# A change to a kernel

A Trainium2 kernel in raw Bass. Each change is traced through the code before it is run; then its result is given, and at the end why.

## The inputs

From the reference program:

~~~python
D_MODEL = 1024
BATCH = 1
SEQ = 256
DEPTH = 1
DEC_BATCH = 8
DEC_SEQ = 4
PAST_LEN = 2048
PAGE_SIZE = 128
D_MIX = D_MODEL
S5_WIDTH = D_MIX // 4
S5_GROUP = 16
S5_GROUPS = S5_WIDTH // S5_GROUP
S5_STATE = 64
RG_WIDTH = D_MIX // 4
RG_BLOCKS = 8
RG_BLOCK = RG_WIDTH // RG_BLOCKS
RG_CONV = 4
RG_C = 8.0
ML_WIDTH = D_MIX // 2
ML_HEADS = 4
ML_DK = ML_WIDTH // ML_HEADS
ML_DV = ML_WIDTH // ML_HEADS
ML_CHUNK = 64
N_EXPERTS = 32
TOP_K = 4
D_FF = D_MODEL
SWIGLU_LIMIT = 7.0
SWIGLU_ALPHA = 1.702
MOE_BLOCK = 128
EPS = 1e-5
IN_SIZES = (S5_WIDTH, RG_WIDTH, RG_WIDTH, ML_WIDTH, ML_WIDTH, ML_WIDTH, ML_WIDTH, ML_HEADS, ML_HEADS)
N_IN = sum(IN_SIZES)
IN_SPLITS = tuple(int(s) for s in np.cumsum(IN_SIZES)[:-1])
kernel_name = "hybrid_s5_rglru_mlstm_moe_step"
F32 = jnp.float32
~~~

The reference program's inputs, by name, type and shape:

~~~text
x_prompt: float32 [1, 256, 1024]
x_sample: float32 [8, 4, 1024]
state_s5_re: float32 [1, 8, 16, 64]
state_s5_im: float32 [1, 8, 16, 64]
state_rg_h: float32 [1, 8, 256]
state_rg_conv: float32 [1, 8, 3, 256]
state_ml_c: float32 [1, 8, 4, 128, 128]
state_ml_n: float32 [1, 8, 4, 128]
state_ml_m: float32 [1, 8, 4]
norm1_g: float32 [1, 1024]
w_in: float32 [1, 1024, 2824]
s5_lambda_re: float32 [1, 16, 64]
s5_lambda_im: float32 [1, 16, 64]
s5_log_step: float32 [1, 16]
s5_b_re: float32 [1, 16, 64, 16]
s5_b_im: float32 [1, 16, 64, 16]
s5_c_re: float32 [1, 16, 16, 64]
s5_c_im: float32 [1, 16, 16, 64]
s5_d: float32 [1, 256]
s5_glu_w: float32 [1, 256, 256]
s5_glu_b: float32 [1, 256]
rg_conv_w: float32 [1, 4, 256]
rg_conv_b: float32 [1, 256]
rg_wa: float32 [1, 8, 32, 32]
rg_ba: float32 [1, 256]
rg_wx: float32 [1, 8, 32, 32]
rg_bx: float32 [1, 256]
rg_lambda: float32 [1, 256]
ml_gate_bias: float32 [1, 8]
ml_norm_g: float32 [1, 512]
w_out: float32 [1, 1024, 1024]
norm2_g: float32 [1, 1024]
router_w: float32 [1, 1024, 32]
router_b: float32 [1, 32]
exp_w1: float32 [1, 32, 1024, 2048]
exp_b1: float32 [1, 32, 2048]
exp_w2: float32 [1, 32, 1024, 1024]
exp_b2: float32 [1, 32, 1024]
final_norm_g: float32 [1024]
~~~

## The kernel

This version passes the check below. Parts that the changes do not touch are left out, as marked.

~~~python
from contextlib import ExitStack
import math
import concourse.bass as bass
from concourse import mybir
ALU = mybir.AluOpType
ACT = mybir.ActivationFunctionType
AX = mybir.AxisListType
F32 = mybir.dt.float32
BF16 = mybir.dt.bfloat16
I32 = mybir.dt.int32
U32 = mybir.dt.uint32
D = 1024
KD = D // 128
TP, NB, NT = 256, 8, 4
TS = NB * NT
T = TP + TS
TILES = [(0, 128), (128, 128), (256, 32)]
# ... lines 18 to 21 left out
NE, TOPK, FF = 32, 4, 1024
NPAIR = NE // 2
SLOTS = 64
# ... lines 25 to 89 left out
def spread(v, axis, n):
    shape = list(v.shape)
    shape[axis] = n
    return v.broadcast_to(shape)
def build_program(nc, a, o):
    ctx = ExitStack()
    with ctx:
        def sb(name, shape, dt=F32):
            return ctx.enter_context(nc.sbuf_tensor(name, shape, dt))
# ... lines 99 to 101 left out
        x1 = sb("x1", [128, 3, D])
        bsplit = sb("bsplit", [128, 3 * D], BF16)
        ident = sb("ident", [128, 128])
        upper = sb("upper", [128, 128], BF16)
        ident_bf = sb("ident_bf", [128, 128], BF16)
# ... lines 107 to 112 left out
        st2 = sb("st2", [128, 16])
        g2c = sb("g2c", [128, 2, KD])
        psum = ctx.enter_context(nc.psum_tensor("psum", [128, 8, 512], F32))
# ... lines 116 to 127 left out
        def ms(name, shape, dt=F32):
            return mx.enter_context(nc.sbuf_tensor(name, shape, dt))
# ... lines 130 to 196 left out
        rb = [x1[:].rearrange("p i n -> p (i n)"), 0]
# ... lines 198 to 209 left out
        rb[1] = 3 * D - (T + 10 * 128)
# ... lines 211 to 221 left out
        y_out = acts[:].rearrange("p (i n) -> p i n", i=3)
        rb = [acts[:], 0]
        gact, sg1, uact = (carve(rb, [128, 2, 512]) for _ in range(3))
        g2b, gfb = sb("g2b", [128, D]), sb("gfb", [128, D])
# ... lines 226 to 230 left out
        gts = sb("gts", [128, 3, NE])
        mskb = sb("mskb", [128, 3, NE], BF16)
        slot = sb("slot", [128, NPAIR + 1, 3, 2])
        sgate = sb("sgate", [128, NPAIR + 1, 3, 2])
# ... lines 235 to 237 left out
        sgt = sb("sgt", [128, T])
        S = sb("S", [128, 2, 3, 2, SLOTS])
        SG = sb("SG", [128, 3, 2, SLOTS])
        yb = sb("yb", [128, 2, 512])
        part2 = sb("part2", [128, D], BF16)
        logit_parts = yb[:, 1, 256:384 + TS]
        chosen_ = yb[:].rearrange("p x n -> p (x n)")[:, 3 * TOPK * NE:6 * TOPK * NE]
        def halves_of(tile_):
            v = tile_.bitcast(BF16)
            return v[:, 0:D], v[:, D:2 * D]
        g2_halves, row_halves = halves_of(g2b[:]), [halves_of(xn[:, i, :]) for i in range(3)]
        parts0 = (g2_halves[0], row_halves[2][0], row_halves[0][1])
        parts1 = (g2_halves[1], row_halves[2][1], row_halves[0][0])
        parted = yb[:].bitcast(BF16).rearrange("p x (y n) -> p (x y) n", y=2)
        aT_bf = aT[:].rearrange("p c n -> p (c n)").bitcast(BF16)
# ... lines 253 to 260 stand in the diff
            return v.rearrange("p (k j s) -> p k s j", k=2, s=2)
        def chunks(part):
            return part.rearrange("p (k s j) -> p k s j", k=2, s=2)
        Sb = S[:].rearrange("p u i x s -> p (u i x s)").bitcast(BF16)[:, 0:2 * 3 * 2 * SLOTS].rearrange(
            "p (u i x s) -> p u i x s", u=2, i=3, x=2)
        sems = {}
        def sem(name):
            if name not in sems:
                sems[name] = ctx.enter_context(nc.semaphore(name))
            return sems[name]
# ... lines 271 to 283 left out
        def bank(name):
            return psum[:, FILLS[name][0], :]
# ... lines 286 to 299 left out
        def spare_half(x, up):
            return gfb[:] if x and up else acts[:, 1024 * (x + 2 * up):1024 * (x + 2 * up) + 1024]
        def w_in_cols(c0_, n):
            return a["w_in"][0][:, c0_:c0_ + n].rearrange("(k p) n -> p k n", p=128)
        def slot_view(s, n):
            return ring[:, s, 0:KD * n].rearrange("p (k n) -> p k n", k=KD)
        WCH = [(U0, 512), (GR0, 512), (1024, 512), (1536, 512), (2048, 512), (2560, 256)]
# ... lines 307 to 314 stand in the diff
            s = il if opening and il < SPARE else (il - 1) % DEPTH
            return s, (ring[:, s, :] if s < 6 else ring_b[:, s - 6, :])
        def slot_filled(il, opening=False):
            s = step_slot(il, opening)[0]
            return sem(f"step_loaded{s}"), 16 if opening and il < SPARE else 16 * ((il - 1) // DEPTH) + 16
        VECTORS = [(name, a[name][0].rearrange("(k p) -> k p", p=128)) for name in
# ... lines 321 to 327 left out
        def _(sp):
# ... lines 329 to 362 left out
            for c in range(6):
                if c == 1:
                    sp.wait_ge(sem("wgate_zero"), 1)
                    sp.dma_start(wgate[:, :, 0:2 * H], w_in_cols(GI0, 2 * H)).then_inc(sem("wgate_loaded"), 16)
                    for x, name in enumerate(("s5_b_re", "s5_b_im")):
                        for gg in range(2):
                            sp.dma_start(b_in[64 * gg:64 * gg + 64, x], a[name][0].rearrange("(j g) p c -> g p j c", g=2)[gg]).then_inc(sem("b_loaded"), 16)
                    for x, name in enumerate(("s5_c_re", "s5_c_im")):
                        for tt in range(2):
                            sp.dma_start(c_in[:, 2 * x + tt, :], a[name][0, 8 * tt:8 * tt + 8].rearrange("g c p -> (g c) p")).then_inc(sem("c_loaded"), 16)
                    for x, name in enumerate(("state_s5_re", "state_s5_im")):
# ... lines 374 to 377 left out
                    sp.dma_start(gb[:], spread(a["ml_gate_bias"][0:1, :], 0, 128)).then_inc(sem("gb_loaded"), 16)
# ... lines 379 to 418 left out
            sp.dma_start(x1[:, 0:2, :], a["x_prompt"][0].rearrange("(i p) n -> p i n", p=128)).then_inc(sem("x1_loaded"), 16)
            sp.dma_start(x1[0:TS, 2, :], a["x_sample"].rearrange("b t n -> (b t) n")).then_inc(sem("x1_loaded"), 16)
# ... lines 421 to 429 left out
            sp.dma_start(rbias[:], spread(a["router_b"][0:1, :], 0, 128)).then_inc(sem("router_loaded"), 16)
# ... lines 431 to 437 left out
            stored = 16 * 10
# ... lines 439 to 458 left out
            with sp.Fori(1, NPAIR // 2 - 1) as q:
                load_pairs(q, q * (2 * STEPS))
            load_pairs(NPAIR // 2 - 1, (NPAIR // 2 - 1) * (2 * STEPS), last=True)
            sp.dma_start(gfb[:], spread(a["final_norm_g"].rearrange("(a n) -> a n", a=1), 0, 128)).then_inc(sem("gf_loaded"), 16)
            def store_rows(n):
                for i in range(2):
# ... lines 465 to 471 stand in the diff
                    with sp.If(most > r * SLOTS):
                        load_pairs(0, r * (NPAIR * STEPS), first=True)
                        with sp.Fori(1, NPAIR // 2 - 1) as q:
                            load_pairs(q, r * (NPAIR * STEPS) + q * (2 * STEPS))
                        load_pairs(NPAIR // 2 - 1, r * (NPAIR * STEPS) + (NPAIR // 2 - 1) * (2 * STEPS), last=True)
                store_rows(3)
                sp.wait_ge(sem("stored"), stored + 96)
            sp.wait_ge(sem("stored"), stored + 48)
        @block.gpsimd
        def _(pool):
# ... lines 482 to 490 left out
            po(g.memset(ident[:], 0.0))
            po(g.affine_select(out=ident[:], in_=ident[:], compare_op=ALU.not_equal, fill=1.0, base=0,
# ... lines 493 to 501 left out
            po(g.memset(ident_bf[:], 0.0))
            po(g.affine_select(out=ident_bf[:], in_=ident_bf[:], compare_op=ALU.not_equal, fill=1.0, base=0,
# ... lines 504 to 515 left out
            po(g.tensor_copy(sel3[:], spread(part_sums[0:96, 0:H].unsqueeze(2), 2, 128)))
            po(g.tensor_copy(selh3[:], spread(part_sums[0:96, 0:H].unsqueeze(2), 2, TS)), "sel3_ready")
# ... lines 518 to 527 left out
            for x in range(3):
                po(g.iota(selid[32 * x:32 * x + 32, :], pattern=[[-2, NPAIR + 1]], base=0, channel_multiplier=1,
# ... lines 530 to 582 left out
        def _(act):
            A = nc.scalar.activation
            def copy_out(name, out, view, scale=1.0, signal=None):
                await_fill(act, name)
                nc.scalar.activation(out, view, ACT.Copy, scale=scale).then_inc(drained[FILLS[name][0]], 1)
# ... lines 588 to 591 left out
            A(nst[:, 12:13], nst[:, 8:9], ACT.Sqrt).then_inc(says_now("table_loaded"), 1)
            for i, (t0, n) in enumerate(TILES):
                act.wait_ge(sem(f"x_loaded{i}"), 16)
                A(x1[0:n, i, :], xn[0:n, i, :], ACT.Square, accum_out=nst[0:n, i:i + 1]).then_inc(says_now("ms_ready"), 1)
                act.wait_ge(*at("ms_ready", i + 1))
                A(nst[:, 4 + i:5 + i], nst[:, i:i + 1], ACT.Sqrt, scale=1.0 / D, bias=nst[:, 8:9]).then_inc(says_now("root_ready"), 1)
# ... lines 598 to 613 left out
            A(g_exp[:, 12:14], rsm[:, 0:2], ACT.Exp, scale=-1.0).then_inc(says_now("act_rg"), 1)
# ... lines 615 to 640 left out
            A(g_exp[:, 0:12], g_exp[:, 0:12], ACT.Exp, scale=-1.0).then_inc(says_now("gate_exp"), 1)
# ... lines 642 to 646 left out
            A(wC[:, 2:4, :], bank("ct")[:, 256:512].rearrange("p (x n) -> p x n", x=2), ACT.Copy, scale=-1.0).then_inc(drained[FILLS["ct"][0]], 1)
# ... lines 648 to 652 left out
            A(mixT[:, 0:2, :], gate[:], ACT.Square, scale=math.sqrt(0.044715)).then_inc(says_now("gate_sq"), 1)
            bias_piece(2)
            def decay(j):
                if j >= 6:
                    act.wait_ge(*at("s5_scanned", j - 5))
                A(decays[j % 6], seg[:], ACT.Copy, scale=sm[:, 5, j:j + 1]).then_inc(says_now("decay_ready"), 1)
# ... lines 659 to 663 left out
            for x in range(2):
                await_fill(act, f"r{x}")
                A(rr[:, x, :], bank(f"r{x}")[:, 0:T], ACT.Sigmoid, bias=vec("rg_ba", x)).then_inc(drained[FILLS[f"r{x}"][0]], 1)
            for x in range(2):
                await_fill(act, f"i{x}")
                A(ri[:, x, :], bank(f"i{x}")[:, 0:T], ACT.Sigmoid, bias=vec("rg_bx", x)).then_inc(drained[FILLS[f"i{x}"][0]], 1)
# ... lines 670 to 674 left out
            A(rows[32:32 + H, :], gsm[0:H, 7, :], ACT.Exp, scale=-1.0).then_inc(says_now("gate_rows_exp"), 1)
# ... lines 676 to 678 left out
            for x in range(2):
                b, f = FILLS[f"r{x}"]
                act.wait_ge(drained[b], f + 1)
                A(rt[:, x, :], rr[:, x, :], ACT.Tanh, scale=rsm[:, 4 + x:5 + x]).then_inc(says_now("rg_tanh"), 1)
            act.wait_ge(*at("rg_tanh", 2))
            for x in range(2):
                A(rr[:, x, :], rr[:, x, :], ACT.Exp, scale=rsm[:, 6 + x:7 + x]).then_inc(says_now("rg_a"), 1)
            act.wait_ge(*at("rg_a", 2))
            A(mixT[:, 2:4, :], rr[:], ACT.Square).then_inc(says_now("rg_sq"), 1)
            act.wait_ge(*at("gate_poly", 1))
            A(mixT[:, 0:2, :], mixT[:, 0:2, :], ACT.Tanh, scale=math.sqrt(2.0 / math.pi)).then_inc(says_now("gate_tanh"), 1)
# ... lines 690 to 692 left out
            A(rt[:], rt[:], ACT.Sqrt).then_inc(says_now("rg_root"), 1)
# ... lines 694 to 722 left out
            act.sem_inc(drained[FILLS["rows"][0]], 1)
            act.wait_ge(*at("table_ready", 2))
            act.wait_ge(*fill_ended("q1"))
            A(qm[:], spread(seg[:].unsqueeze(1), 1, H), ACT.Copy, scale=0.0).then_inc(says_now("qm_zero"), 1)
            act.wait_ge(*at("ind_ready", 1))
            A(wsm[:], wsm[:], ACT.Copy, scale=rtok[:, 2, 2:3]).then_inc(says_now("wsm_ready"), 1)
            def probabilities(h):
                await_fill(act, f"mb{h}")
                A(E[:, h, 0:256], bank(f"mb{h}")[:, 0:256], ACT.Exp, scale=-1.0, bias=rtok[:, 0, h:h + 1]).then_inc(sem("act_self"), 1)
                A(E[:, h, 256:384], bank(f"mb{h}")[:, 256:384], ACT.Exp, scale=-1.0, bias=rtok[:, 1, h:h + 1]).then_inc(
                    drained[FILLS[f"mb{h}"][0]], 1)
                copy_out(f"st{h}", stS[:, h, :], bank(f"st{h}")[:, 0:384])
            def s5_tanh(x):
                act.wait_ge(*at("s5_poly", x + 1))
                A(rt[:, x, :], rt[:, x, :], ACT.Tanh, scale=math.sqrt(2.0 / math.pi)).then_inc(says_now("s5_tanh"), 1)
# ... lines 738 to 753 left out
            A(E2, bank("smp")[:, 0:TS], ACT.Exp, scale=-1.0, bias=rtok[:, 2, 0:1]).then_inc(sem("act_self"), 1)
# ... lines 755 to 757 left out
            for i in range(2):
                await_fill(act, f"kt{i}")
                for h in range(H):
                    A(kw[:, i, h, :], bank(f"kt{i}")[:, 128 * h:128 * h + 128], ACT.Copy, scale=rtok[:, i, 64 + h:65 + h]).then_inc(
                        says_now("kw_ready"), 1)
                act.wait_ge(*at("kw_ready", 4 * i + 4))
                act.sem_inc(drained[FILLS[f"kt{i}"][0]], 1)
# ... lines 765 to 768 left out
            for n in range(NB):
                A(vw[:, n, :], v2, ACT.Copy, scale=wsm[:, n:n + 1]).then_inc(says_now("vw_ready"), 1)
            s5_tanh(0)
            for i in range(2):
                for hh in range(2):
                    name, r0 = f"nu{i}{hh}", 4 * i + 2 * hh
                    await_fill(act, name)
                    for x in range(2):
                        if r0 + x:
                            act.wait_ge(*at("nsq_ready", r0 + x))
                        A(squares, bank(name)[:, 129 * x:129 * x + 128], ACT.Square,
                          accum_out=rsm[:, 16 + r0 + x:17 + r0 + x]).then_inc(says_now("nsq_ready"), 1)
# ... lines 781 to 786 left out
            act.sem_inc(drained[FILLS["rgT"][0]], 1)
            act.dma_start(o[4][0, 0].rearrange("(a x n) -> a x n", a=1, x=2), stage[0:1, 1:3, :]).then_inc(sem("stored"), 16)
            act.dma_start(o[11][0].rearrange("b (x n) -> b x n", x=2), stage[1:9, 1:3, :]).then_inc(sem("stored"), 16)
            act.dma_start(o[5][0, 0].rearrange("t (x n) -> t x n", x=2), stage[0:3, 3:5, :]).then_inc(sem("stored"), 16)
            act.dma_start(o[12][0].rearrange("b t (x n) -> (b t) x n", x=2), stage[3:27, 3:5, :]).then_inc(sem("stored"), 16)
# ... lines 792 to 794 left out
            act.sem_inc(drained[FILLS["s5T"][0]], 1)
# ... lines 796 to 798 left out
            A(squares, bank("nu2")[:, 0:128], ACT.Square, accum_out=rsm[:, 24:25]).then_inc(says_now("nsq_ready"), 1)
            copy_out("nu2", nuS[:, 8, :], bank("nu2")[:, 0:129])
            act.wait_ge(*at("nvar_ready", 1))
            A(rsm[:, 32:41], rsm[:, 32:41], ACT.Sqrt).then_inc(says_now("nroot_ready"), 1)
# ... lines 803 to 809 left out
            for h in range(H):
                await_fill(act, f"yT{h}")
                A(mixT[:, 4 + h, 0:TP], bank(f"yT{h}")[:, 0:TP], ACT.Copy, scale=vec("ml_norm_g", h)).then_inc(drained[FILLS[f"yT{h}"][0]], 1)
# ... lines 813 to 816 left out
            for x in range(2):
                await_fill(act, f"glu{x}")
                A(ri[:, x, :], bank(f"glu{x}")[:, 0:T], ACT.Sigmoid, bias=vec("s5_glu_b", x), scale=0.5).then_inc(
# ... lines 820 to 822 left out
            for x in range(2):
                src = stage[:, 5 + x, :]
                act.dma_start(o[2 + x][0, 0].rearrange("(j g) p -> j (g p)", g=2), src[0:J5, :]).then_inc(sem("stored"), 16)
                act.dma_start(o[9 + x][0].rearrange("b (j g) p -> (b j) (g p)", g=2), src[J5:9 * J5, :]).then_inc(sem("stored"), 16)
# ... lines 827 to 829 left out
            act.sem_inc(drained[FILLS["nT"][0]], 1)
            act.dma_start(o[14][0].rearrange("b h k -> (b h) k"), stage[0:32, 0, :]).then_inc(sem("stored"), 16)
            act.dma_start(o[7][0, 0], stage[32:36, 0, :]).then_inc(sem("stored"), 16)
            def mean_square(m, i):
                n = TILES[i][1]
                act.wait_ge(*at("x1_added", m + 1))
                A(gfb[0:n, :], x1[0:n, i, :], ACT.Square, accum_out=st2[0:n, i:i + 1]).then_inc(says_now("ms2_ready"), 1)
                act.wait_ge(*at("ms2_ready", m + 1))
                A(st2[0:n, 4 + i:5 + i], st2[0:n, i:i + 1], ACT.Sqrt, scale=1.0 / D, bias=st2[0:n, 12:13]).then_inc(says_now("root2_ready"), 1)
# ... lines 839 to 853 left out
            A(xn[:, 1, :], x1[:, 1, :], ACT.Copy, scale=st2[:, 5:6]).then_inc(says_now("rows_scaled"), 1)
# ... lines 855 to 869 left out
            def pair_steps(gp, t, onward):
                def sigmoid(x):
                    act.wait_ge(sem("g_clipped"), gp * 2 + 1 + x)
                    A(sg1[:, x, :], gact[:, x, :], ACT.Sigmoid, scale=1.702).then_inc(sem("sig_ready"), 1)
                def turned(x):
                    act.wait_ge(sem("aT_ready"), gp * 2 + 1 + x)
                    A(aT[:, 4 * x:4 * x + 4, :], psum[:, x, :].rearrange("p (k n) -> p k n", k=4), ACT.Copy).then_inc(sem("aT_copied"), 1)
                def gates_turned():
                    act.wait_ge(sem("sgt_ready"), gp + 1)
                    A(sgt[:], psum[:, 2 if onward else 6, 0:T], ACT.Copy).then_inc(sem("sgt_copied"), 1)
# ... lines 880 to 894 left out
                A(yb[:, 0, :], psum[:, 4, :], ACT.Copy).then_inc(sem("y_copied"), 1)
                act.wait_ge(sem("step_done"), gp * STEPS + STEPS)
                A(yb[:, 1, :], psum[:, 5, :], ACT.Copy).then_inc(sem("y_copied"), 1)
# ... lines 898 to 900 left out
            def part_of(dst, rows_):
                A(chunks(dst), by_chunk(rows_), ACT.Copy).then_inc(sem("part_made"), 1)
# ... lines 903 to 942 left out
            def split_third():
# ... lines 944 to 952 left out
                act.sem_inc(sem("rows_split"), 1)
            def sweep(t0, opening=False):
# ... lines 955 to 964 left out
                    gathered(t0, 2)
                    gathered(t0, 3)
                with act.Fori(0, NPAIR // 2 - 1) as q:
                    two_pairs(t0 + q)
                two_pairs(t0 + (NPAIR // 2 - 1), last=True)
            act.wait_ge(*at("count_ready", 1))
# ... lines 971 to 986 stand in the diff
                with act.Fori(1, SWEEPS) as r:
                    with act.If(most > r * SLOTS):
                        sweep(r * (NPAIR // 2))
                last_norm(3)
        @block.vector
        def _(dve):
            n_self = [0]
            V = nc.vector
            def dv(ins, s=None, value=None):
                if s is None:
                    n_self[0] += 1
                    ins.then_inc(sem("dve_self"), 1)
                    dve.wait_ge(sem("dve_self"), n_self[0])
                else:
                    ins.then_inc(s, 1)
# ... lines 1002 to 1008 left out
            TT, TSC, STT = V.tensor_tensor, V.tensor_scalar, V.scalar_tensor_tensor
            def log1p(out, y, acc, tmp1, tmp2):
                dv(TSC(acc, y, 2.0, None, ALU.add))
                dv(V.reciprocal(acc, acc))
# ... lines 1013 to 1015 left out
                for k in range(8, 0, -1):
                    dv(STT(out=acc, in0=acc, scalar=1.0 / (2 * k + 1), in1=tmp2, op0=ALU.add, op1=ALU.mult))
                dv(STT(out=acc, in0=acc, scalar=1.0, in1=tmp1, op0=ALU.add, op1=ALU.mult))
                dv(TSC(out, acc, 2.0, None, ALU.mult))
            V.memset(warm, 1.0).then_inc(sem("warm_ready"), 1)
            dv(V.memset(st2[:], 1.0))
            dv(V.memset(st2[:, 12:13], EPS))
# ... lines 1023 to 1029 left out
            V.tensor_reduce(part_sums, ident[:].rearrange("p (j c) -> p c j", j=4)[:, 0:2 * H], AX.X, ALU.add).then_inc(sem("part_sums_ready"), 1)
            for i, (t0, n) in enumerate(TILES):
                dve.wait_ge(*at("root_ready", i + 1))
                dv(V.reciprocal(nst[:, 4 + i:5 + i], nst[:, 4 + i:5 + i]))
# ... lines 1034 to 1036 left out
            for k in (0, 2, 4, 5):
                i, hf = k // 2, k % 2
                t0, n = TILES[i]
                await_fill(dve, f"hT{k}")
                drains(TT(hT[:, 4 * hf:4 * hf + 4, t0:t0 + n], bank(f"hT{k}").rearrange("p (k n) -> p k n", k=4)[:, :, 0:n],
                          spread(vec("norm1_g")[:, 4 * hf:4 * hf + 4].unsqueeze(2), 2, n), ALU.mult), f"hT{k}")
# ... lines 1043 to 1167 left out
            drains(TT(by_b(wd[:, TP:T]), by_b(ap[:, TP:T]), spread(mlast.unsqueeze(2), 2, NT), ALU.subtract), "grows")
# ... lines 1169 to 1194 left out
            def s5_scan(j):
# ... lines 1196 to 1215 left out
                dve.sem_inc(drained[k + 1], 1)
# ... lines 1217 to 1220 left out
            def s5_value(x):
                await_fill(dve, f"ys{x}")
                drains(STT(out=xc[:, x, :], in0=uT[:, x, :], scalar=vec("s5_d", x), in1=bank(f"ys{x}")[:, 0:T],
# ... lines 1224 to 1315 left out
            V.tensor_reduce(part_adds, ident[:].rearrange("p (j c) -> p c j", j=4), AX.X, ALU.add).then_inc(sem("part_adds_ready"), 1)
# ... lines 1317 to 1357 left out
            def added_half(i, c):
                n, name = TILES[i][1], f"wo{i}{c}"
                await_fill(dve, name)
                xs = x1[0:n, i, 512 * c:512 * c + 512]
                drains(TT(xs, xs, bank(name)[0:n, :], ALU.add), name)
                if c == 1:
                    dve.sem_inc(says_now("x1_added"), 1)
# ... lines 1365 to 1367 left out
            for c in range(4):
                xs = x1[0:TS, 2, 256 * c:256 * c + 256]
                ins_ = TT(xs, xs, bank("wo2")[TS * c:TS * c + TS, 0:256], ALU.add)
                drains(ins_, "wo2") if c == 3 else dv(ins_)
            dve.sem_inc(says_now("x1_added"), 1)
            dve.wait_ge(sem("router_loaded"), 32)
            dve.wait_ge(sem("g2_loaded"), 48)
            TT(rw[:], rw[:], spread(g2c[:, 0, :].unsqueeze(2), 2, NE), ALU.mult).then_inc(sem("router_ready"), 1)
            added_half(1, 0)
            dve.wait_ge(sem("cp_stored"), 16)
            dve.wait_ge(sem("stored"), 16 * 10)
# ... lines 1379 to 1386 left out
            says(choose(slice(0, 3, 2), 2), "mask_ready", 1)
# ... lines 1388 to 1390 left out
            for u in range(2):
                select_tiles(u, slice(0, 3, 2)).then_inc(sem("s_first"), 1)
            added_half(1, 1)
            dve.wait_ge(*at("root2_ready", 3))
            says(V.reciprocal(st2[:, 5:6], st2[:, 5:6]), "rows_scale", 1)
# ... lines 1396 to 1398 left out
            says(choose(slice(1, 2), 1), "mask_ready", 2)
            says(TT(gk[:, :, 0:TOPK], top[:, :, 0:TOPK], spread(top[:, :, 0:1], 2, TOPK), ALU.subtract), "top_diff", 1)
# ... lines 1401 to 1403 left out
            TT(S[:, :, 1], spread(slot[:, 0:2, 1, :].unsqueeze(3), 3, SLOTS), slots_of_two(), ALU.is_equal).then_inc(sem("s_ready"), 1)
            drains(V.tensor_reduce(st2[:, 8:9], bank("cum1")[:, 0:NE], AX.X, ALU.max), "cum1")
            def wide(v, p):
                return spread(v[:, bass.ds(p, 1), :, :].rearrange("p a i x -> p (a i) x").unsqueeze(3), 3, SLOTS)
            def add_combined(g0, banks):
                for c, (i, nn) in enumerate(UNITS):
                    dve.wait_ge(sem("combine_ready"), g0 * len(UNITS) + c + 1)
                    n = TILES[i][1]
                    if i < 2:
                        dst = x1[0:n, i, 512 * nn:512 * nn + 512]
                        TT(dst, dst, psum[0:n, banks[c], :], ALU.add).then_inc(sem("combine_added"), 1)
                    else:
                        for w in range(4):
                            dst = x1[0:n, i, 256 * w:256 * w + 256]
                            TT(dst, dst, psum[n * w:n * w + n, banks[c], 0:256], ALU.add).then_inc(sem("combine_added"), 1)
            LOOP_BANKS = (6, 7, 6, 7, 6)
            WAITED = 4
            def end_residuals(gp, r):
                dve.wait_ge(sem("combine_added"), gp * ADDS)
# ... lines 1423 to 1437 stand in the diff
            def split_rests():
                TT(S_first.rearrange("p u i x s -> p (u i) x s"),
                   spread(slot[:, 0:2, :, :].rearrange("p a i x -> p (a i) x").unsqueeze(3), 3, SLOTS), slots4, ALU.is_equal).then_inc(sem("s_again"), 1)
                row0, row1, row2 = half_of(xn[:, 0, :], 1), half_of(xn[:, 1, :], 1), half_of(xn[0:TS, 2, :], 1)
                dve.wait_ge(sem("part_made"), 1)
                rest_of(row0, half_of(parts0[0], 1))
# ... lines 1444 to 1466 left out
            def pair_steps(q, gp, t, u, first=False, onward=False, last=False, opening=False):
# ... lines 1468 to 1475 left out
                TT(SG[:], S[:, u] if opening else Sb[:, u], wide(sgate, p), ALU.mult).then_inc(sem("sg_ready"), 1)
# ... lines 1477 to 1484 left out
                for x in range(2):
                    dve.wait_ge(sem("w1_done"), gp * 3 + 2 * x + 1)
                    TSC(gact[:, x, :], psum[:, x, :], 7.0, None, ALU.min).then_inc(sem("g_clipped"), 1)
# ... lines 1488 to 1491 left out
                    dl(TSC(uact[:, x, :], psum[:, 2 + x, :], 7.0, -7.0, ALU.min, ALU.max))
                    dve.wait_ge(sem("g_clipped"), gp * 2 + 1 + x)
                    dl(STT(out=uact[:, x, :], in0=uact[:, x, :], scalar=1.0, in1=gact[:, x, :], op0=ALU.add, op1=ALU.mult))
# ... lines 1495 to 1503 left out
            def sweep(t0, r, opening=False):
                two_pairs(0, t0, first=True, opening=opening)
                with dve.Fori(1, NPAIR // 2 - 1) as q:
                    two_pairs(q, t0 + q)
                two_pairs(NPAIR // 2 - 1, t0 + (NPAIR // 2 - 1), last=True)
                end_residuals(t0 * 2 + (NPAIR - 1), r)
            says(V.tensor_copy(cnt[:], st2[:, 8:9]), "count_ready", 1)
            dve.wait_ge(*at("top_exp", 1))
            dv(V.tensor_reduce(gk[:, :, 4:5], gk[:, :, 0:TOPK], AX.X, ALU.add))
            dv(V.reciprocal(gk[:, :, 4:5], gk[:, :, 4:5]))
            dv(TT(gk[:, :, 0:TOPK], gk[:, :, 0:TOPK], spread(gk[:, :, 4:5], 2, TOPK), ALU.mult))
            dv(TT(weighted, chosen, by_choice(gk, slice(0, 3)), ALU.mult))
            dv(V.tensor_reduce(gts[:], weighted.rearrange("p i k e -> p i e k"), AX.X, ALU.add))
            for i, (t0, n) in enumerate(TILES):
                dv(V.tensor_copy(pairs(sgate, i, n), src(gts[0:n, i, :])))
            for w in (1, 2):
                dv(V.tensor_copy(slot[TS * w:TS * w + TS, 0:NPAIR, 2, :], slot[0:TS, 0:NPAIR, 2, :]))
            dve.wait_ge(sem("s_ready"), 1)
# ... lines 1522 to 1532 stand in the diff
                end_sums_kept(0)
                dve.wait_ge(sem("stored"), 16 * 13)
                with dve.Fori(1, SWEEPS) as r:
                    with dve.If(most > r * SLOTS):
                        TSC(iota_s[:], iota_s[:], float(SLOTS), None, ALU.add).then_inc(sem("slots_moved"), 1)
                        dve.wait_ge(sem("slots_moved"), r)
                        dve.wait_ge(sem("sg_ready"), r * NPAIR)
                        select(0).then_inc(sem("s_ready"), 1)
                        select_bias(0).then_inc(sem("selb_ready"), 1)
                        dve.wait_ge(sem("s_ready"), r * (NPAIR // 2) + 1)
                        sweep(r * (NPAIR // 2), r)
                        end_sums_kept(r)
                dve.sem_inc(sem("sums_done"), 1)
                last_rows(3)
        @block.tensor
        def _(pe):
            M, TR = nc.tensor.matmul, nc.tensor.transpose
            def keep_warm(n):
                for _ in range(n):
                    M(psum[:, 7, :], warm[:, 0:128], warm, start=True, stop=True)
# ... lines 1553 to 1555 left out
            def turn_half(k):
                i, hf = k // 2, k % 2
                t0, n = TILES[i]
                pe.wait_ge(*at("xn_ready", i + 1))
                await_bank(pe, f"hT{k}")
                for c in range(4):
                    m = TR(bank(f"hT{k}")[:, 128 * c:128 * c + n], xn[0:n, i, (4 * hf + c) * 128:(4 * hf + c + 1) * 128], ident[0:n, 0:n])
# ... lines 1563 to 1567 left out
            TR(bank("vec")[:, 0:NVEC], vrow[0:NVEC, :], ident[0:NVEC, 0:NVEC])
# ... lines 1569 to 1588 left out
            def tokens(name, c, col, i):
                await_bank(pe, name)
                t0, n = TILES[i]
# ... lines 1592 to 1939 left out
            def bias(bk, col):
# ... lines 1941 to 1943 left out
            def gather_first(c, tiles):
                for i in tiles:
                    n = TILES[i][1]
                    m = M(psum[:, (6, 7, 4, 5)[c], 0:256], xn[0:n, i, 256 * (c // 2) + c % 2:256 * (c // 2) + 256:2],
# ... lines 1948 to 1956 left out
            bias(2, 1024)
            ends_fill(logits(1), "lg1")
            bias(0, 0)
# ... lines 1960 to 1966 left out
            bias(3, 1536)
            for _ in range(3):
                M(psum[:, 5, 0:256], ones_bf[0:96, :], bsplit[0:96, 0:256], start=True, stop=True)
# ... lines 1970 to 1980 left out
            bias(1, 512)
            def gather(part, halves=(0, 1)):
                pe.wait_ge(sem("rows_split"), 1)
                pieces = [(part_, 128, 0) for part_ in parts0] + [(part_, 128, 1) for part_ in parts1] + [(part2[:], 3 * TS, 2)]
                for c in range(4 * part + 2 * halves[0], 4 * part + 2 * halves[-1] + 2):
                    for x, (rows_, n, i) in enumerate(pieces):
                        m = M(psum[:, 6 + c // 2 % 2, 256 * (c % 2):256 * (c % 2) + 256], rows_[0:n, 128 * c:128 * c + 128],
# ... lines 1988 to 1990 left out
            def gather_opening(half):
# ... lines 1992 to 1996 left out
                for c in (2 * half, 2 * half + 1):
                    for x, (rows_, n, i) in enumerate(pieces):
                        m = M(psum[:, 6 + half, 256 * (c % 2):256 * (c % 2) + 256], rows_[0:n, 128 * c:128 * c + 128],
                              S_first[0:n, :, i].rearrange("p u x s -> p u (x s)"), start=(x == 0), stop=(x == len(pieces) - 1))
                m.then_inc(sem("gather_ready"), 1)
            def combine(c, bk):
                i, nn = UNITS[c]
                t0, n = TILES[i]
                if i < 2:
                    m = M(psum[0:n, bk, :], sgt[:, t0:t0 + n], yb[:, nn, :], start=True, stop=True)
                else:
                    for w in range(4):
                        m = M(psum[n * w:n * w + n, bk, 0:256], sgt[:, t0:t0 + n], yb[:, w // 2, 256 * (w % 2):256 * (w % 2) + 256],
# ... lines 2010 to 2022 stand in the diff
                def await_step(w):
                    il = STEPS * u + w
                    filled_slot, value = slot_filled(il, in_spare)
                    pe.wait_ge(filled_slot, t * 48 + value)
                    return step_slot(il, in_spare)[1]
                def both(w):
# ... lines 2029 to 2041 left out
                def w1_step(k):
# ... lines 2043 to 2045 left out
                    for bk in (0, 2, 1, 3):
                        for x in range(2):
                            m = M(psum[64 * x:64 * x + 64, bk, :], xg[:, k, u, 64 * x:64 * x + 64],
# ... lines 2049 to 2054 left out
                def last_w1_steps():
# ... lines 2056 to 2061 left out
                    for bk in (0, 2, 1, 3):
                        for k in ks:
                            for x in range(2):
                                cols = w[k][x][:, 512 * bk:512 * bk + 512] if k in w else spare_cols(x, bk)
                                m = M(psum[64 * x:64 * x + 64, bk, :], xg[:, k, u, 64 * x:64 * x + 64],
# ... lines 2067 to 2071 left out
                def w2_step(j):
                    w = both(W1_STEPS + j)
                    ending = last and j == 3
                    for s, nn in ((0, 0), (0, 1), (1, 0), (1, 1)) if j < 3 or ending else ((0, 0), (1, 0), (0, 1), (1, 1)):
                        if ending and (s, nn) == (1, 0):
                            pe.wait_ge(sem("end_filled"), t * 2 + (16 - 2 * (NPAIR // 2 - 1)))
                        for x in range(2):
                            m = M(psum[64 * x:64 * x + 64, 4 + nn, :], aT[:, 2 * j + s, 64 * x:64 * x + 64],
                                  w[x][:, 1024 * s + 512 * nn:1024 * s + 512 * nn + 512], start=False, stop=(j == 3 and s == 1))
                        if j == 3 and (s, nn) == (1, 0):
                            m.then_inc(sem("y0_done"), 1)
                    step_ends(m, W1_STEPS + j)
                def turn_activations(x):
                    pe.wait_ge(sem("act_ready"), gp * 2 + 1 + x)
                    for c in range(4):
                        m = TR(psum[:, x, 128 * c:128 * c + 128], gact[:, x, c:512:4], ident[:])
# ... lines 2088 to 2094 left out
                if not opening:
                    pe.wait_ge(sem("selb_ready"), gp + 1)
                    for bk in range(4):
                        if bk == 2 and combining:
                            pe.wait_ge(sem("sgt_copied"), gp)
                        bias(bk, 512 * bk)
                last_steps = KD - 1
                w1_order = (0, 1, 2, 3, 5, 6, last_steps) if in_spare else range(KD if last else KD - 1)
                for k in w1_order:
# ... lines 2104 to 2107 left out
                    if combining and k < 3:
                        for c in (2 * k, 2 * k + 1) if k < 2 else (4,):
                            if c < 2:
                                pe.wait_ge(sem("y_copied"), gp * 2 - 1)
                            else:
                                if c == 2:
                                    pe.wait_ge(sem("y_copied"), gp * 2)
                                pe.wait_ge(sem("combine_added"), (gp - 1) * ADDS + c - 1)
# ... lines 2116 to 2122 left out
                    if onward and k == 4:
                        pe.wait_ge(sem("combine_added"), gp * ADDS)
# ... lines 2125 to 2131 left out
                else:
                    pe.wait_ge(sem("xg_copied"), t * 4 + 4)
                    if combining:
                        pe.wait_ge(sem("combine_added"), gp * ADDS)
                    turn_gates(6)
                    turn_activations(0)
                for nn in range(2):
                    m = bias(4 + nn, 2 * FF + 512 * nn)
# ... lines 2140 to 2145 left out
                if last:
                    pe.wait_ge(sem("sgt_copied"), gp + 1)
                    for c in range(len(END_UNITS)):
# ... lines 2149 to 2154 left out
            def sweep(t0, r, opening=False):
                if not opening:
                    pe.wait_ge(sem("s_ready"), t0 + 1)
                    gather(0)
                two_pairs(t0, first=True, opening=opening)
                with pe.Fori(1, NPAIR // 2 - 1) as q:
                    two_pairs(t0 + q)
                two_pairs(t0 + (NPAIR // 2 - 1), last=True)
                gp = t0 * 2 + (NPAIR - 1)
# ... lines 2164 to 2173 stand in the diff
                with pe.Fori(1, SWEEPS) as r:
# ... lines 2175 to 2180 stand in the diff
        "rg_wx", "rg_bx", "rg_lambda", "ml_gate_bias", "ml_norm_g", "w_out", "norm2_g", "router_w", "router_b",
        "exp_w1", "exp_b1", "exp_w2", "exp_b2", "final_norm_g"]
_STATES = lambda b: [(1, b, G5, P5), (1, b, G5, P5), (1, b, 256), (1, b, 3, 256), (1, b, H, DK, DK), (1, b, H, DK), (1, b, H)]
_OUTS = [(1, TP, D), (NB, NT, D)] + _STATES(1) + _STATES(NB)
def kernel(**inputs):
    import numpy as _np
# ... lines 2187 to 2194 left out
    outs = [nc.dram_tensor(f"out_{i}_dram", shape, F32, kind="ExternalOutput").ap() for i, shape in enumerate(_OUTS)]
# ... lines 2196 to 2198 left out
~~~

## The check

Each version is built for the chip and then run in the instruction-level simulator with its race detector on. The run must end, and the outputs must be finite and agree with the reference within bounds. A version can fail by a data race, a semaphore race, a deadlock, NaN or inf, wrong values, a read of memory that it has not written, or a refusal by the build. The simulator fills memory that was never written with NaN and refuses most reads of bytes that still belong to an earlier tile. The race detector takes semaphore waits and drains, with what follows from them, as order. Queue order serves between TensorE's matmuls and transposes, except in the row-tile case below; on another engine it does not order a compute instruction's write after an earlier compute instruction's read, whatever the distance. It also counts as data races, when nothing orders them, two engines on one PSUM bank and 32-partition quadrant, reads included; two matmuls from different row tiles of one tiling mode into one bank and quadrant; and two Pool instructions in which different Q7 cores both read or both write the same 16 partitions, the cores being counted from each operand's start partition. A wait on an engine's compute instruction covers its earlier compute instructions. Most reads of SBUF or PSUM bytes last written under another tensor's name are refused, padding included.

## Change 1, to the kernel above

~~~diff
--- before.py
+++ after.py
@@ -253,8 +253,16 @@
         second2 = aT_bf[:, 0:D]
         S_first = aT_bf[:, D:D + 2 * 3 * 2 * SLOTS].rearrange("p (u i x s) -> p u i x s", u=2, i=3, x=2)
         def summed(i):
-            b = (6, 0, 2)[i]
-            return psum[0:TILES[i][1], b:b + 2, :].rearrange("p b n -> p (b n)")
+            b = (6, 0)[i]
+            return psum[:, b:b + 2, :].rearrange("p b n -> p (b n)")
+        def end_parts(c):
+            i, nn = END_UNITS[c]
+            if i < 2:
+                return [(psum[:, END_BANKS[c], :], x1[:, i, 512 * nn:512 * nn + 512])]
+            return [(psum[TS * w:TS * w + TS, END_BANKS[c], 0:256], x1[0:TS, i, 256 * w:256 * w + 256]) for w in range(4)]
+        sample_sums = psum[:, 2, 0:256]
+        quarters = gts[:, 0, :]
+        gf_quarters = SG[:].rearrange("p i x s -> p (i x s)")[:, 0:256]
         def half_of(v, h):
             return v[:, 512 * h:512 * h + 512]
         def by_chunk(v):
@@ -307,8 +315,8 @@
         W1_STEPS, STEPS = KD, 12
         DEPTH = 8
         UNITS = [(0, 0), (1, 0), (0, 1), (1, 1), (2, None)]
-        END_UNITS = [(0, 0), (0, 1), (1, 0), (1, 1), (2, 0), (2, 1)]
-        END_BANKS = (6, 7, 0, 1, 2, 3)
+        END_UNITS = [(0, 0), (0, 1), (1, 0), (1, 1), (2, None)]
+        END_BANKS = (6, 7, 0, 1, 2)
         ADDS = 8
         SPARE = 4
         def step_slot(il, opening=False):
@@ -465,7 +473,7 @@
                     sp.wait_ge(sem("y_final"), n + i + 1)
                     sp.dma_start(o[0][0, 128 * i:128 * i + 128, :], y_out[:, i, :]).then_inc(sem("stored"), 16)
                 sp.wait_ge(sem("y_final"), n + 3)
-                sp.dma_start(o[1].rearrange("b t n -> (b t) n"), y_out[0:TS, 2, :]).then_inc(sem("stored"), 16)
+                sp.dma_start(o[1].rearrange("b t (w n) -> w (b t) n", w=4), y_out[:, 2, 0:256]).then_inc(sem("stored"), 16)
             store_rows(0)
             with sp.If(most > SLOTS):
                 with sp.Fori(1, SWEEPS) as r:
@@ -971,16 +979,21 @@
             most = act.value_load(cnt[127:128, 0:1], min_val=0, max_val=T)
             def last_norm(n):
                 A(st2[:, 14:15], st2[:, 12:13], ACT.Sqrt).then_inc(sem("table_reloaded"), 1)
-                for i, (t0, rows_) in enumerate(TILES):
+                for i in range(2):
                     if n == 0:
                         act.wait_ge(sem("end_ready"), 2 * i + 2)
                     else:
                         act.wait_ge(sem("sums_done"), 1)
-                    A(psum[0:rows_, 4:6, :].rearrange("p b n -> p (b n)"), summed(i), ACT.Square,
-                      accum_out=st2[0:rows_, i:i + 1]).then_inc(sem("ms3_ready"), 1)
+                    A(psum[:, 4:6, :].rearrange("p b n -> p (b n)"), summed(i), ACT.Square,
+                      accum_out=st2[:, i:i + 1]).then_inc(sem("ms3_ready"), 1)
                     act.wait_ge(sem("ms3_ready"), n + i + 1)
-                    A(st2[0:rows_, 4 + i:5 + i], st2[0:rows_, i:i + 1], ACT.Sqrt, scale=1.0 / D, bias=st2[0:rows_, 12:13]).then_inc(
+                    A(st2[:, 4 + i:5 + i], st2[:, i:i + 1], ACT.Sqrt, scale=1.0 / D, bias=st2[:, 12:13]).then_inc(
                         sem("root3_ready"), 1)
+                if n == 0:
+                    act.wait_ge(sem("end_ready"), len(END_UNITS))
+                A(psum[:, 4, 0:256], sample_sums, ACT.Square, accum_out=st2[:, 2:3]).then_inc(sem("ms3_ready"), 1)
+                act.wait_ge(sem("quarters_added"), n // 3 + 1)
+                A(st2[:, 6:7], psum[:, 3, 0:1], ACT.Sqrt, scale=1.0 / D, bias=st2[:, 12:13]).then_inc(sem("root3_ready"), 1)
             sweep(0, opening=True)
             last_norm(0)
             with act.If(most > SLOTS):
@@ -1423,15 +1436,16 @@
                 dve.wait_ge(sem("sgt_copied"), gp + 1)
                 dve.wait_ge(sem("aT_copied"), gp * 2 + 2)
                 dve.wait_ge(sem("end_opened"), r * len(END_UNITS) + len(END_UNITS))
-                for c, (i, nn) in enumerate(END_UNITS):
-                    n = TILES[i][1]
-                    V.tensor_copy(psum[0:n, END_BANKS[c], :], x1[0:n, i, 512 * nn:512 * nn + 512]).then_inc(sem("residual_in"), 1)
+                for c in range(len(END_UNITS)):
+                    for sums, rows_ in end_parts(c):
+                        V.tensor_copy(sums, rows_).then_inc(sem("residual_in"), 1)
+                V.tensor_reduce(quarters, ident[:].rearrange("p (w t) -> p t w", w=4), AX.X, ALU.add).then_inc(sem("quarters_ready"), 1)
             def end_sums_kept(r):
                 dve.wait_ge(sem("end_ready"), r * len(END_UNITS) + len(END_UNITS))
-                for c, (i, nn) in enumerate(END_UNITS):
-                    n = TILES[i][1]
-                    V.tensor_copy(x1[0:n, i, 512 * nn:512 * nn + 512], psum[0:n, END_BANKS[c], :]).then_inc(sem("combine_added"), 1)
-                dve.sem_inc(sem("combine_added"), ADDS - len(END_UNITS))
+                for c in range(len(END_UNITS)):
+                    for sums, rows_ in end_parts(c):
+                        V.tensor_copy(rows_, sums).then_inc(sem("combine_added"), 1)
+                dve.wait_ge(sem("combine_added"), (r + 1) * (NPAIR * ADDS))
             def rest_of(rows_, part):
                 v = by_chunk(rows_)
                 TT(v, v, chunks(part), ALU.subtract).then_inc(sem("rest_made"), 1)
@@ -1522,11 +1536,18 @@
             most = dve.value_load(cnt[127:128, 0:1], min_val=0, max_val=T)
             def last_rows(n):
                 dve.wait_ge(sem("gf_loaded"), 16)
-                for i, (t0, rows_) in enumerate(TILES):
+                for w in range(4):
+                    q = slice(TS * w, TS * w + TS)
+                    dv(V.tensor_copy(gf_quarters[q], gfb[q, 256 * w:256 * w + 256]))
+                for i in range(3):
                     dve.wait_ge(sem("root3_ready"), n + i + 1)
-                    dv(V.reciprocal(st2[0:rows_, 4 + i:5 + i], st2[0:rows_, 4 + i:5 + i]))
-                    STT(out=y_out[0:rows_, i, :], in0=summed(i), scalar=st2[0:rows_, 4 + i:5 + i], in1=gfb[0:rows_, :],
-                        op0=ALU.mult, op1=ALU.mult).then_inc(sem("y_final"), 1)
+                    dv(V.reciprocal(st2[:, 4 + i:5 + i], st2[:, 4 + i:5 + i]))
+                    if i < 2:
+                        STT(out=y_out[:, i, :], in0=summed(i), scalar=st2[:, 4 + i:5 + i], in1=gfb[:],
+                            op0=ALU.mult, op1=ALU.mult).then_inc(sem("y_final"), 1)
+                    else:
+                        STT(out=y_out[:, i, 0:256], in0=sample_sums, scalar=st2[:, 4 + i:5 + i], in1=gf_quarters,
+                            op0=ALU.mult, op1=ALU.mult).then_inc(sem("y_final"), 1)
             sweep(0, 0, opening=True)
             last_rows(0)
             with dve.If(most > SLOTS):
@@ -2010,13 +2031,23 @@
                               start=True, stop=True)
                 m.then_inc(sem("combine_ready"), 1)
             def open_end(c):
-                n = TILES[END_UNITS[c][0]][1]
-                M(psum[0:n, END_BANKS[c], :], ident_bf[0:64, 0:n], spread(ident_bf[0:64, 127:128], 1, 512), start=True, stop=False).then_inc(
+                n = 512 if END_UNITS[c][0] < 2 else 256
+                M(psum[:, END_BANKS[c], 0:n], ident_bf[0:64, :], spread(ident_bf[0:64, 127:128], 1, n), start=True, stop=False).then_inc(
                     sem("end_opened"), 1)
             def combine_end(c):
                 i, nn = END_UNITS[c]
                 t0, n = TILES[i]
-                M(psum[0:n, END_BANKS[c], :], sgt[:, t0:t0 + n], yb[:, nn, :], start=False, stop=True).then_inc(sem("end_ready"), 1)
+                if i < 2:
+                    m = M(psum[:, END_BANKS[c], :], sgt[:, t0:t0 + n], yb[:, nn, :], start=False, stop=True)
+                else:
+                    for w in range(4):
+                        m = M(psum[n * w:n * w + n, END_BANKS[c], 0:256], sgt[:, t0:t0 + n], yb[:, w // 2, 256 * (w % 2):256 * (w % 2) + 256],
+                              start=False, stop=True)
+                m.then_inc(sem("end_ready"), 1)
+            def add_quarters(n, r):
+                pe.wait_ge(sem("ms3_ready"), n + 3)
+                pe.wait_ge(sem("quarters_ready"), r + 1)
+                M(psum[:, 3, 0:1], spread(quarters.unsqueeze(1), 1, 4), st2[:, 2:3], start=True, stop=True).then_inc(sem("quarters_added"), 1)
             def pair_steps(gp, t, u, first=False, onward=False, last=False, opening=False):
                 narrow = first or last
                 in_spare = opening and u == 0
@@ -2164,10 +2195,11 @@
                 pe.wait_ge(sem("sgt_copied"), gp + 1)
                 for c in range(len(END_UNITS)):
                     pe.wait_ge(sem("y_copied"), gp * 2 + (1 if c == 0 else 2))
-                    pe.wait_ge(sem("residual_in"), r * len(END_UNITS) + c + 1)
+                    pe.wait_ge(sem("residual_in"), r * ADDS + (c + 1 if c < 4 else ADDS))
                     combine_end(c)
                 pe.sem_inc(sem("combine_ready"), len(UNITS))
             sweep(0, 0, opening=True)
+            add_quarters(0, 0)
             pe.wait_ge(*at("count_ready", 1))
             most = pe.value_load(cnt[127:128, 0:1], min_val=0, max_val=T)
             with pe.If(most > SLOTS):
@@ -2175,6 +2207,7 @@
                     with pe.If(most > r * SLOTS):
                         pe.wait_ge(sem("combine_added"), r * (NPAIR * ADDS))
                         sweep(r * (NPAIR // 2), r)
+                add_quarters(3, 0)
 _INS = ["x_prompt", "x_sample", "state_s5_re", "state_s5_im", "state_rg_h", "state_rg_conv", "state_ml_c",
         "state_ml_n", "state_ml_m", "norm1_g", "w_in", "s5_lambda_re", "s5_lambda_im", "s5_log_step", "s5_b_re",
         "s5_b_im", "s5_c_re", "s5_c_im", "s5_d", "s5_glu_w", "s5_glu_b", "rg_conv_w", "rg_conv_b", "rg_wa", "rg_ba",
~~~

### Trace

1. The diff, in order.
- Views: `summed` keeps prompt tiles only (banks 6-7 and 0-1); `end_parts`, `sample_sums` (bank 2, columns 0:256), `quarters` (in `gts`) and `gf_quarters` (in `SG`) are new.
- `END_UNITS` and `END_BANKS` go from 6 to 5; bank 3 leaves.
- SP: the sample store reads `y_out[:, 2, 0:256]`.
- ACT `last_norm`: two prompt tiles, then the sample over 128 partitions, with a wait on `quarters_added` and a Sqrt from bank 3.
- DVE: `end_residuals` and `end_sums_kept` go by parts; `quarters_ready` is new; a `sem_inc` gives way to a wait.
- DVE `last_rows`: four gain copies, then three norms.
- PE: `open_end`, `combine_end`, `add_quarters`, the residual wait, two new calls.

2. Layout. The sample has 32 rows of 1024. Part w puts columns 256w..256w+255 of `x1[0:TS, 2]` at PSUM partitions 32w..32w+31 of bank 2. `combine_end` writes `psum[n * w:n * w + n, 2, 0:256]` from `yb[:, w // 2, 256 * (w % 2)...]`: w=0 gives yb 0, 0:256; w=3 gives yb 1, 256:512. These match. Start partitions 0, 32, 64 and 96 are legal column tiles, and 256 fp32 values fit a bank.

3. Do these `start=False` matmuls add? `open_end(4)` writes bank 2, columns 0:256, on 128 partitions with `start=True`. The product is `ident_bf[0:64, :]` against column 127 rows 0:64, all zero. The Trainium skill's PSUM page says any matmul write sets the bits of its columns in the written quadrants, and VectorE writes leave them. The residual copy lands over zeros and all four matmuls accumulate onto it. No later `start=True` falls in bank 2 before `combine_end(4)`.

4. Counts of `residual_in`. Per sweep DVE gives 4 + 4 = 8 = `ADDS`. PE waits `r * ADDS + (c + 1 if c < 4 else ADDS)`: in r=0 this is 1, 2, 3, 4, 8; in r=1 it is 9..12, 16. So bank 2 is entered by PE only after all four copies into it. Other overlaps are on different banks.

5. Counts of `end_opened` and `end_ready`. The opening loop runs `range(len(END_UNITS))`, so 5 per sweep; DVE waits 5r + 5. Its inner lines 2149-2154 are left out. `end_ready` gives 5 per sweep; ACT waits 2 (banks 6, 7), 4 (banks 0, 1), then 5. DVE waits 5r + 5. The sample's increment is on its last matmul, and matmuls complete in order.

6. Counts of `combine_added`. In a sweep 15 pairs give 120. `end_sums_kept` gives 4 + 4 = 8, total 128 = NPAIR * ADDS, so the removed `sem_inc(..., ADDS - len(END_UNITS))` is made up. The new wait is 128(r+1), reached by DVE's own issued copies: 128 for r=0, 256 for r=1. `end_residuals` waits 8 * (16r + 15), also met. PE's gate `r * (NPAIR * ADDS)` is still exact.

7. `ms3_ready` and `root3_ready`. Round n=0 gives 1, 2, 3; PE waits 3; ACT then waits `quarters_added` 1. Round n=3 gives 4, 5, 6; PE waits 6; ACT waits 3//3 + 1 = 2. DVE waits `root3_ready` n+1..n+3. PE needs nothing from a later ACT instruction, so there is no cycle. The second call stands in PE's `If(most > SLOTS)`, as `last_norm(3)` does in ACT's.

8. The matmul's value. `ident` viewed as "p (w t) -> p t w" and reduced over w gives quarters[k, t] = 1 where k mod 32 = t. Spread four times, column m sums st2[k, 2] over k ≡ m mod 32, the four quarter sums of one row. Column 2 is written on all partitions by the Square. The operands are both fp32 from SBUF, the output is 128 partitions by one column. The stationary view is [128, 4, 32] with a zero step; whether the builder wants a flat stationary view is not shown, though an access pattern of three dims is within the ISA tensor layout.

9. Does `add_quarters(3, 0)` read `quarters` too early, since `quarters_ready >= 1` is old by then? In sweep r DVE rewrites the same bytes. PE also waits `ms3_ready` 6, whose ACT instructions follow `act.wait_ge(sem("sums_done"), 1)`. DVE's `sem_inc(sums_done)` is a sequencer increment, but each executed `end_sums_kept(r)` now waits for its own copies, issued after the reduce. That completes the rewrite before `sums_done`. Closed by the wait on `(r + 1) * (NPAIR * ADDS)`.

10. The opposite direction: DVE rewriting `quarters` in sweep 1 against PE's first read. PE's matmul raises `quarters_added`, ACT's Sqrt follows and raises `root3_ready` 3, and DVE waited on that in `last_rows(0)`. Ordered. The initial write over `gts` follows DVE reads that `dv` waited out.

11. Bank 3. Its last reader in a sweep is DVE's `uact` clip for x=1; the `quarters_ready` wait and the `act_ready` chain put PE after it in round 0. In round 3 step 9's chain does. ACT's read of bank 3 against PE's bias writes in sweep 1: that Sqrt raises `root3_ready` 3, DVE passes it, then gives the copies that make `combine_added` 128, which PE awaits. ACT's scratch writes to banks 4 and 5 follow the same chain; the sample's Square into bank 4 comes after `ms3_ready` n+2.

12. `gf_quarters` in `SG`. PE's last read of `SG` is the gate transpose; `end_residuals` waits `sgt_copied` gp+1 before `last_rows`. The next sweep's `TT(SG[:], ...)` must follow the STT that reads `gf_quarters`. DVE order alone would not count, but `end_sums_kept(0)` waits on later DVE increments, which cover the STT. The four copies are `dv`-waited and cover all 128 partitions by 256 columns, so no stale byte is read. `gfb[q, 256w...]` starts in the same quadrant as its output.

13. `last_rows` for the sample: one PSUM input, one SBUF input and a [128,1] scalar, legal. It writes `y_out[:, 2, 0:256]` on 128 partitions; that is the first half of `uact[:, 0]`. PE transposes `gact`, not `uact`; hidden lines 1488-1491 may hold other readers, but partitions 0:32 of it were written at this moment before.

14. `st2`: column 12 is EPS on all partitions and columns 4..6 are now full. ACT's second write of column 2 follows `quarters_added` 1; of column 6, `sums_done`.

15. The store. The DRAM side is [4, 32, 256] in order w, (b t), n; the SBUF side [128, 256]. Row 32w + bt matches element for element, and partitions come from dim 0. The shapes differ in rank with equal counts; the Trainium skill does not say whether a builder refuses that. The count stays three stores, so DVE's wait of 16 * 13 holds, and it guards the second writing of `y_out`.

16. Weighing. Every count and ordering closes. The riskiest new access is PE's second read of `quarters`, closed by DVE's wait on `combine_added` ahead of `sums_done`. What remains is builder acceptance of the rank-differing store and the three-dim stationary view. The forecast is a pass, with a build refusal as the chief alternative.

Verdict before the run: it passes the check (chance of passing: 82 in 100).

### Result

The version was refused by the build.

~~~text
AssertionError: matmul: the stationary operand (lhsT) lowers to [[96, 128], [0, 4], [1, 32]], which must be a [K, M] pattern with exactly one free dimension (got 3 dims including the partition dim); slice or rearrange lhsT so its free dims merge (the compiler back end: "RHS AP can only have one free dimension")
  line 2229, in kernel: build_program(nc, args, outs)
  line 1568, in build_program: @block.tensor
  line 2202, in _: add_quarters(0, 0)
  line 2050, in add_quarters: M(psum[:, 3, 0:1], spread(quarters.unsqueeze(1), 1, 4), st2[:, 2:3], start=True, stop=True).then_inc(sem("quarters_added"), 1)
~~~

## Trying a fix

Step 8 left this open: `spread(quarters.unsqueeze(1), 1, 4)` lowers to [[96, 128], [0, 4], [1, 32]], and the zero step cannot merge with the 32 columns. A repair needs a flat [128, 32] stationary view, sent to each quadrant; no other printed matmul has such a view.

~~~diff
--- before.py
+++ after.py
@@ -2048,5 +2048,7 @@
                 pe.wait_ge(sem("ms3_ready"), n + 3)
                 pe.wait_ge(sem("quarters_ready"), r + 1)
-                M(psum[:, 3, 0:1], spread(quarters.unsqueeze(1), 1, 4), st2[:, 2:3], start=True, stop=True).then_inc(sem("quarters_added"), 1)
+                for w in range(4):
+                    m = M(psum[TS * w:TS * w + TS, 3, 0:1], quarters, st2[:, 2:3], start=True, stop=True)
+                m.then_inc(sem("quarters_added"), 1)
             def pair_steps(gp, t, u, first=False, onward=False, last=False, opening=False):
                 narrow = first or last
~~~

`quarters` alone has one free dimension of 32, and four matmuls over K=128 give all 128 partitions the same sums as before. Each start=True clears only its own quadrant of bank 3. The single increment stands on the last matmul, which completes last, so the counts stay. The remaining risk is a later fault hidden by the refusal, such as the store whose sides differ in rank or a race in the second round; a pass is likelier. Chance of passing: 82 in 100.

The patched version passed the check.

The run confirms that the flat view is accepted and that the counts and orders hold in the simulator on the paths that it executed; the patched version was not run on a chip. The patch cures the fault. It gives up only the single matmul: four take its place, one per 32 partitions, with the same sums. The words before the patch that no other printed matmul has such a view hold for the refused view only: `combine` and `combine_end` already send the flat [128, 32] view `sgt[:, t0:t0 + n]`, with n = 32, to each quadrant. Nor is sending it to each quadrant the only repair: storing the four repeats in a flat buffer of 128 columns would also give one free dimension and keep one matmul.

## Why change 1 failed

The rule comes from the build's message: a stationary operand is a `[K, M]` pattern with exactly one free dimension. Here the two free dimensions, of 4 and 32, would merge only if the outer step equalled the inner step times the inner count, 32. Before the change nothing needed such a view: the `accum_out` of one Square over a whole row gave the sample's full sum, with no matmul after it.

On a chip. The build refuses this version, so no program exists and nothing reaches a chip.

The trace in hindsight. Step 8 went wrong. It formed the right shape, "[128, 4, 32] with a zero step", and then let it through because "an access pattern of three dims is within the ISA tensor layout". The general operand layout was taken to cover the weight operand, which the builder restricts further. Step 16 kept the view as a residual risk but still forecast a pass.

The printed code gave a hint. The stationary operands of other matmuls have one free dimension, such as `rows_[0:n, 128 * c:128 * c + 128]`, `sgt[:, t0:t0 + n]` and `ident_bf[0:64, :]`. A view with two free dimensions, `S_first[0:n, :, i].rearrange("p u x s -> p u (x s)")`, stands on the moving side.

Step 15's doubt about the sample store is unfounded: the patched version keeps that store and passed. Step 3, on the columns of bank 2, stands.

To carry over. When a change feeds a matmul a broadcast or rearranged view as the stationary operand, write out its step and count pairs and check that the free dimensions merge into one. A multi-dimensional view on the moving side, as with `S_first`, says nothing about the stationary side.
